# A change to a kernel

A Trainium2 kernel in Tile for eight cores. Each change is traced through the code before it is run; then its result is given, and at the end why.

## The inputs

From the reference program:

~~~python
D_MODEL = 1024
BATCH = 1
SEQ = 256
DEPTH = 2
N_A_LAYERS = DEPTH // 2
N_B_LAYERS = DEPTH - N_A_LAYERS
D_FF = 4 * D_MODEL
NORM_EPS = 1e-6
CHUNK = 128
SGU_WIDTH = D_MODEL
SGU_GROUPS = 8
SGU_GROUP_DIM = SGU_WIDTH // SGU_GROUPS
N_HEADS = 16
N_KV_HEADS = 4
HEADS_PER_GROUP = N_HEADS // N_KV_HEADS
HEAD_DIM = D_MODEL // N_HEADS
CMP_BLOCK = 32
CMP_STRIDE = 16
CMP_HIDDEN = 4 * HEAD_DIM
SEL_BLOCK = 64
N_SELECT = 16
WINDOW = 512
Q_BLOCK = 16
N_BRANCH = 3
FORCE_SCORE = 1e4
kernel_name = 'yoco_gmlp_nsa_hybrid'
_drawn_inputs = setup_float32
def setup_float32(seed: int = 0) -> dict:
    key = jax.random.key(0)
    ks = jax.random.split(key, 32)
    f32 = jnp.float32
    D = D_MODEL
    n = lambda k, shape, s: jax.random.normal(k, shape, f32) * s
    HD = N_HEADS * HEAD_DIM
    return {
        'x': n(ks[0], (BATCH, SEQ, D), 1.0),
        'c': n(ks[1], (BATCH, D), 1.0),
        'ada_w': n(ks[2], (DEPTH, D, 6 * D), D ** -0.5),
        'ada_b': n(ks[3], (DEPTH, 6 * D), 0.05),
        'norm_g': 1.0 + n(ks[4], (DEPTH, 4, D), 0.1),
        'a_w_in': n(ks[5], (N_A_LAYERS, D, 2 * SGU_WIDTH), D ** -0.5),
        'a_ln_g': 1.0 + n(ks[6], (N_A_LAYERS, SGU_WIDTH), 0.1),
        'a_ln_b': n(ks[7], (N_A_LAYERS, SGU_WIDTH), 0.05),
        'a_w_s': n(ks[8], (N_A_LAYERS, SGU_GROUPS, CHUNK, CHUNK), CHUNK ** -0.5),
        'a_b_s': 1.0 + n(ks[9], (N_A_LAYERS, SGU_GROUPS, CHUNK), 0.1),
        'a_w_out': n(ks[10], (N_A_LAYERS, SGU_WIDTH, D), SGU_WIDTH ** -0.5),
        'kv_ada_w': n(ks[11], (D, 2 * D), D ** -0.5),
        'kv_ada_b': n(ks[12], (2 * D,), 0.05),
        'kv_norm_g': 1.0 + n(ks[13], (D,), 0.1),
        'kv_w': n(ks[14], (D, 2 * N_BRANCH * N_KV_HEADS * HEAD_DIM), D ** -0.5),
        'cmp_pos': n(ks[15], (2, CMP_BLOCK, HEAD_DIM), 0.5),
        'cmp_w1': n(ks[16], (2, CMP_BLOCK * HEAD_DIM, CMP_HIDDEN), (CMP_BLOCK * HEAD_DIM) ** -0.5),
        'cmp_b1': n(ks[17], (2, CMP_HIDDEN), 0.05),
        'cmp_w2': n(ks[18], (2, CMP_HIDDEN, HEAD_DIM), CMP_HIDDEN ** -0.5),
        'cmp_b2': n(ks[19], (2, HEAD_DIM), 0.05),
        'b_w_in': n(ks[20], (N_B_LAYERS, D, HD + N_BRANCH * N_HEADS), D ** -0.5),
        'b_w_out': n(ks[21], (N_B_LAYERS, HD, D), HD ** -0.5),
        'ff_w_in': n(ks[22], (DEPTH, D, D_FF), D ** -0.5),
        'ff_w_out': n(ks[23], (DEPTH, D_FF, D), D_FF ** -0.5),
    }
def setup_float32(seed=0):
    import zlib
    import numpy as np
    out = dict(_drawn_inputs(seed))
    spreads = {}
    factors = {'a_ln_b': 3.981, 'cmp_b1': 6.759, 'cmp_b2': 3.673}
    for name, (base, spread) in spreads.items():
        noise = np.random.default_rng([zlib.crc32(name.encode()), seed]).standard_normal(out[name].shape)
        drawn = base * np.exp(spread * noise) if base else spread * noise
        out[name] = __import__('jax').numpy.asarray(drawn.astype(out[name].dtype))
    for name, factor in factors.items():
        out[name] = (out[name] * factor).astype(out[name].dtype)
    return out
def setup_inputs():
    return {k: jnp.asarray(v).astype(jnp.bfloat16) for k, v in setup_float32(0).items()}
~~~

## The kernel

This version passes the check below.

~~~python
import math
from concourse import mybir
from concourse.replica_groups import (
    PhysicalAddress,
    get_dma_mask_from_physical,
    logical_to_physical_core_id,
)
import concourse.bass as bass
AF = mybir.ActivationFunctionType
ALU = mybir.AluOpType
AX = mybir.AxisListType
BF = mybir.dt.bfloat16
F32 = mybir.dt.float32
GROUPS = [list(range(8))]
ALL = ("core_a", "core_b", "hbm")
EPS = 1e-6
NEG = -1e30
def input_shard_spec():
    return {
        "c": (None, ALL),
        "ada_w": (None, ALL, None),
        "kv_ada_w": (ALL, None),
        "a_ln_g": (None, ALL),
        "a_ln_b": (None, ALL),
        "a_w_s": (None, ALL, None, None),
        "a_b_s": (None, ALL, None),
        "a_w_out": (None, ALL, None),
        "b_w_out": (None, ALL, None),
        "ff_w_in": (None, None, ALL),
        "ff_w_out": (None, ALL, None),
        "cmp_pos": ("hbm", None, None),
        "cmp_w1": ("hbm", None, None),
        "cmp_b1": ("hbm", None),
        "cmp_w2": ("hbm", None, None),
        "cmp_b2": ("hbm", None),
    }
def kernel(tc, ins, outs):
    nc = tc.nc
    out = outs[0]
    V, S, G, T = nc.vector, nc.scalar, nc.gpsimd, nc.tensor
    vpid = nc.vector.partition_id()
    with tc.sbuf_pool(name="w", bufs=1) as wp, tc.sbuf_pool(name="a", bufs=1) as sp, \
            tc.sbuf_pool(name="big", bufs=2) as bp, \
            tc.psum_pool(name="ps", bufs=5) as pa, tc.psum_pool(name="pt", bufs=2) as pb, \
            tc.psum_pool(name="pw", bufs=1) as pw, tc.manual_schedule():
        def sb(name, shape, dt=BF):
            return sp.tile(shape, dt, name=name)
        def big(name, shape, dt=BF):
            return bp.tile(shape, dt, name=name)
        def acc(shape, dt=F32):
            return pa.tile(shape, dt, name="acc")
        def acc2(shape, dt=F32):
            return pb.tile(shape, dt, name="tp")
        def after(i, dep):
            if dep is not None:
                tc.add_manual_dep(i.ins, dep.ins.name, mybir.DependencyInfo(
                    mybir.DependencyClass.Sync, mybir.DependencyReason.DATA), reason="paced load")
        def dma(dst, src, dep=None, eng=None):
            after((eng or nc.sync).dma_start(out=dst, in_=src), dep)
        def wt(name, shape, dt=BF):
            return wp.tile(shape, dt, name=name)
        def coll(outs_, n):
            return tc.collective(replica_groups=GROUPS, shared_outs=outs_, sems=n)
        c_sb = wt("c_sb", [128, 1])
        dma(c_sb[:], ins["c"].rearrange("o p -> p o"))
        ada0 = wt("ada0", [128, 6144])
        dma(ada0[:, 0:1024], ins["ada_w"][0, :, 0:1024], eng=nc.scalar)
        S.preload_act_table_set("natural_log_exp_and_others")
        dma(ada0[:, 1024:2048], ins["ada_w"][0, :, 1024:2048])
        xa = wt("xa", [128, 2, 1024])
        dma(xa[:, 0], ins["x"][0, 0:128, :])
        dma(xa[:, 1], ins["x"][0, 128:256, :])
        vrow = wt("vrow", [23, 1024])
        dma(vrow[0:8], ins["norm_g"].rearrange("l q d -> (l q) d"), eng=nc.scalar)
        dma(vrow[8:20], ins["ada_b"].rearrange("l (q d) -> (l q) d", d=1024), eng=nc.scalar)
        pid = nc.sync.partition_id()
        grp = pid // 2
        half = pid % 2
        awin = wt("awin", [128, 8, 256])
        awv = ins["a_w_in"][0].rearrange("(p c) f -> p c f", c=8)
        dma(awin[:, 0:4, 128:256], awv[:, 0:4, bass.ds(1024 + 128 * pid, 128)])
        ones = sb("ones", [128, 256])
        V.memset(ones[:], 1.0)
        zer = sb("zer", [128, 128])
        V.memset(zer[:], 0.0)
        ident = sb("ident", [128, 128])
        G.affine_select(out=ident[:], in_=ones[:, 0:128], pattern=[[-1, 128]], compare_op=ALU.is_equal, fill=0.0,
                        base=0, channel_multiplier=1)
        cmask = sb("cmask", [128, 128])
        cmask2 = sb("cmask2", [128, 2, 256])
        V.memset(cmask2[:], 0.0)
        frow = sb("frow", [128, 512])
        krow = sb("krow", [128, 3, 2, 64])
        vrow_ = sb("vrow_", [128, 128])
        qrow = sb("qrow", [128, 134])
        kc2 = sb("kc2", [128, 2, 16])
        for z in (kc2, frow, krow, vrow_, qrow):
            V.memset(z[:], 0.0)
        xmask = sb("xmask", [128, 2, 16])
        dma(vrow[20:22], ins["kv_ada_b"].rearrange("(q d) -> q d", d=1024), eng=G)
        dma(vrow[22:23], ins["kv_norm_g"].rearrange("(o d) -> o d", o=1), eng=G)
        ws = wt("ws", [128, 128])
        lng = wt("lng", [128, 128])
        lnb = wt("lnb", [1, 128])
        bs = wt("bs", [1, 128])
        epst = sb("epst", [128, 1], F32)
        V.memset(epst[:], EPS)
        le8 = sb("le8", [128, 1], F32)
        V.memset(le8[:], math.log(8.0 * EPS))
        cT = sb("cT", [128, 16])
        V.memset(cT[:], 0.0)
        warm_ps = pw.tile([128, 512], F32, name="warm")
        def warm(n):
            for _ in range(n):
                T.matmul(warm_ps[:, 0:256], lhsT=ones[:, 0:128], rhs=ones[:], start=True, stop=True)
        ce = sb("ce", [128, 1], F32)
        S.activation(ce[:], c_sb[:], AF.Exp, scale=-1.0)
        V.tensor_scalar(out=ce[:], in0=ce[:], scalar1=1.0, scalar2=None, op0=ALU.add)
        V.reciprocal(out=ce[:], in_=ce[:])
        cact16 = sb("cact16", [128, 16])
        V.tensor_tensor(out=cact16[:], in0=ce[:].broadcast_to([128, 16]), in1=c_sb[:].broadcast_to([128, 16]), op=ALU.mult)
        cact = cact16[:, 0:1]
        def mods_mm(name, srcs):
            n = 8 * len(srcs)
            ps = acc2([128, n, 16])
            for i, w in enumerate(srcs):
                if i:
                    warm(2)
                for k in range(8):
                    T.matmul(ps[:, 8 * i + k], lhsT=w[:, k::8], rhs=cact16[:], start=True, stop=True)
            part = sb(name + "p", [128, n], F32)
            ci = V.tensor_copy(out=part[:], in_=ps[:, :, 0])
            ev = sb(name + "e", [128, 8, n], F32)
            return part, ev, ci
        def mods_sum(name, ev, n, biases):
            m = sb(name, [128, n], F32)
            V.tensor_reduce(out=m[:], in_=ev[:].rearrange("p r f -> p f r"), axis=AX.X, op=ALU.add)
            for lo, q0, nq in biases:
                V.tensor_tensor(out=m[:, lo:lo + 8 * nq].rearrange("p (q c) -> p q c", c=8),
                                in0=m[:, lo:lo + 8 * nq].rearrange("p (q c) -> p q c", c=8),
                                in1=vt[:, :, q0:q0 + nq].rearrange("p c q -> p q c"), op=ALU.add)
            return m
        def scale_of(name, sc, q):
            s = sb(name, [128, 8], F32)
            V.scalar_tensor_tensor(out=s[:], in0=sc, scalar=1.0, in1=vt[:, :, q], op0=ALU.add, op1=ALU.mult)
            return s
        def gate_of(name, gm, q):
            s = sb(name, [128, 8], F32)
            V.tensor_tensor(out=s[:], in0=gm, in1=vt[:, :, q], op=ALU.mult)
            return s
        def bcopy(name, src):
            s = sb(name, [128, 8])
            V.tensor_copy(out=s[:], in_=src)
            return s
        def ada(w, q):
            return w[:, 1024 * q:1024 * q + 1024]
        warm(12)
        m0ap, m0ae, ci = mods_mm("m0a", [ada(ada0, 0), ada(ada0, 1)])
        with coll([m0ae[:]], 1) as cc:
            inc = cc.remote_dma_broadcast_einops(m0ae[:], m0ap[:], remote_sem=cc.sems[0], repeat="R p f -> S p R f")
            cc.wait_inc(cc.sems[0], inc, acquire=[m0ae[:]])
        dma(ws[:], ins["a_w_s"][0, 0], eng=G)
        dma(lng[:], ins["a_ln_g"][:, :].broadcast_to([128, 128]), eng=G)
        dma(lnb[:], ins["a_ln_b"][:, :], eng=G)
        dma(bs[:], ins["a_b_s"][0], eng=G)
        G.affine_select(out=cmask[:], in_=zer[:], pattern=[[-1, 128]], compare_op=ALU.is_ge, fill=NEG,
                        base=0, channel_multiplier=1)
        for k in range(2):
            G.affine_select(out=xmask[:, k, :], in_=zer[:, 0:16], pattern=[[-16, 16]], compare_op=ALU.is_ge,
                            fill=NEG, base=128 * k - 31, channel_multiplier=1)
        G.memset(xmask[:, :, 15:16], -1e29)
        dma(awin[:, 4:8, 128:256], awv[:, 4:8, bass.ds(1024 + 128 * pid, 128)], dep=ci)
        dma(awin[:, :, 0:128], awv[:, :, bass.ds(128 * pid, 128)], dep=ci)
        for q in range(2, 6):
            dma(ada0[:, 1024 * q:1024 * q + 1024], ins["ada_w"][0, :, 1024 * q:1024 * q + 1024], dep=ci)
        xtok = wt("xtok", [32, 1024])
        dma(xtok[:], ins["x"][0, bass.ds(32 * pid, 32), :])
        def rstd(dst, src, scale):
            S.activation(dst, src, AF.Ln, bias=epst[0:dst.shape[0], :], scale=scale)
            S.activation(dst, dst, AF.Exp, scale=-0.5)
        ssx = sb("ssx", [128, 2, 2], F32)
        rx = sb("rx", [128, 2], F32)
        xn = sb("xn", [128, 2, 1024])
        scr = sb("scr", [128, 512])
        scr2 = sb("scr2", [128, 512])
        vt = sb("vt", [128, 8, 23])
        warm(3)
        pvt = acc2([128, 8, 24], BF)
        for c in range(8):
            T.transpose(pvt[:, c, 0:23], vrow[:, c::8], ident[0:23, 0:23])
        for k in range(2):
            S.activation(scr[:], xa[:, k, 0:512], AF.Square, accum_out=ssx[:, k, 0:1])
            V.scalar_tensor_tensor(out=scr2[:], in0=xa[:, k, 512:1024], scalar=1.0, in1=xa[:, k, 512:1024],
                                   op0=ALU.mult, op1=ALU.mult, accum_out=ssx[:, k, 1:2])
            V.tensor_tensor(out=rx[:, k:k + 1], in0=ssx[:, k, 0:1], in1=ssx[:, k, 1:2], op=ALU.add)
        V.tensor_copy(out=vt[:], in_=pvt[:, :, 0:23])
        for k in range(2):
            rstd(rx[:, k:k + 1], rx[:, k:k + 1], 1.0 / 1024)
        S.preload_act_table_set("gelu_apprx_tanh_and_others")
        V.tensor_scalar(out=xn[:, 0], in0=xa[:, 0], scalar1=rx[:, 0:1], scalar2=None, op0=ALU.mult)
        V.tensor_scalar(out=xn[:, 1], in0=xa[:, 1], scalar1=rx[:, 1:2], scalar2=None, op0=ALU.mult)
        m0a = mods_sum("m0a", m0ae, 16, [(0, 8, 2)])
        s_0 = scale_of("s_0", m0a[:, 8:16], 0)
        sh_0 = m0a[:, 0:8]
        hT = sb("hT", [128, 8, 256])
        warm(8)
        tps = [acc([128, 2, 256], BF) for _ in range(4)]
        for k in range(2):
            for c in range(8):
                T.transpose(tps[c // 2][:, c % 2, 128 * k:128 * k + 128], xn[:, k, c::8], ident[:])
        for c in range(8):
            tp = tps[c // 2][:, c % 2]
            if c in (4, 5, 7):
                S.activation(hT[:, c], tp, AF.Identity, bias=sh_0[:, c:c + 1], scale=s_0[:, c:c + 1])
            else:
                V.tensor_scalar(out=hT[:, c], in0=tp, scalar1=s_0[:, c:c + 1], scalar2=sh_0[:, c:c + 1],
                                op0=ALU.mult, op1=ALU.add)
        pv = [acc([128, 128]) for _ in range(2)]
        pu = acc([128, 256])
        for c in (0, 1, 2, 4, 3, 5, 6, 7):
            for k in range(2):
                T.matmul(pv[k][:], lhsT=hT[:, c, 128 * k:128 * k + 128], rhs=awin[:, c, 128:256],
                         start=(c == 0), stop=(c == 7))
        for c in range(8):
            T.matmul(pu[:], lhsT=awin[:, c, 0:128], rhs=hT[:, c], start=(c == 0), stop=(c == 7))
        vg = sb("vg", [128, 2, 128], F32)
        st = sb("st", [128, 2, 6], F32)
        for k in range(2):
            S.activation(vg[:, k], pv[k][:], AF.Gelu_apprx_tanh)
            sti = V.bn_stats(out=st[:, k], in_=vg[:, k])
        ste = sb("ste", [128, 8, 12], F32)
        cm = coll([ste[:]], 1)
        cc = cm.__enter__()
        inc = cc.remote_dma_broadcast_einops(ste[:], st[:].rearrange("p k s -> p (k s)"), remote_sem=cc.sems[0],
                                             repeat="R p f -> S p R f")
        uT = sb("uT", [128, 256])
        S.activation(uT[:], pu[:], AF.Gelu_apprx_tanh)
        S.preload_act_table_set("natural_log_exp_and_others")
        cc.wait_inc(cc.sems[0], inc, acquire=[ste[:]])
        cm.__exit__(None, None, None)
        awout = wt("awout", [128, 1024])
        dma(awout[:], ins["a_w_out"][0], dep=sti)
        w1a = wt("w1", [128, 8, 512])
        w2a = wt("w2", [128, 4, 1024])
        def ff_loads(w1, w2, l):
            a = ins["ff_w_in"][l].rearrange("(p c) f -> p c f", c=8)
            b = ins["ff_w_out"][l].rearrange("(c p) f -> p c f", p=128)
            return ([(w1[:, 2 * i:2 * i + 2], a[:, 2 * i:2 * i + 2]) for i in range(4)],
                    [(w2[:, i], b[:, i]) for i in range(4)])
        l1a, l2a = ff_loads(w1a, w2a, 0)
        for d, s_ in l1a:
            dma(d, s_, dep=sti)
        wsm = sb("wsm", [128, 128])
        G.affine_select(out=wsm[:], in_=ws[:], pattern=[[-1, 128]], compare_op=ALU.is_ge, fill=0.0,
                        base=0, channel_multiplier=1)
        for b in range(2):
            V.tensor_copy(out=cmask2[:, b, 128:256], in_=cmask[:])
        vsel = sb("vsel", [128, 8, 16])
        V.memset(vsel[:], 0.0)
        vsel2 = sb("vsel2", [128, 16])
        V.tensor_copy(out=vsel2[:], in_=vsel[:, bass.ds((vpid // 2) * 2, 1), :].rearrange("p o f -> p (o f)"))
        warm(8)
        tpw = acc2([128, 128], BF)
        T.transpose(tpw[:], wsm[:], ident[:])
        wT = sb("wT", [128, 128])
        V.tensor_copy(out=wT[:], in_=tpw[:])
        tpx = acc2([128, 8, 32], BF)
        for c in range(8):
            T.transpose(tpx[:, c], xtok[:, c::8], ident[0:32, 0:32])
        x0 = sb("x0", [128, 8, 32], F32)
        m0bp = sb("m0bp", [128, 24], F32)
        pmo = acc2([128, 24])
        def m0b_mm(qs_):
            for q in qs_:
                for k in range(8):
                    T.matmul(pmo[:, 8 * q + k:8 * q + k + 1], lhsT=ada(ada0, 2 + q)[:, k::8], rhs=cact,
                             start=True, stop=True)
        prs = acc([1, 128])
        T.matmul(prs[:], lhsT=ones[:, 0:1], rhs=wT[:], start=True, stop=True)
        m0b_mm([0, 1])
        rs = sb("rs", [1, 128])
        mv = sb("mv", [128, 2, 2], F32)
        for k in range(2):
            V.bn_aggr(out=mv[:, k], in_=ste[:, :, 6 * k:6 * k + 6])
        V.tensor_copy(out=rs[:], in_=prs[:])
        rv = sb("rv", [128, 2], F32)
        vc = sb("vc", [128, 2, 128])
        wr = sb("wr", [128, 2, 128])
        gm = sb("gm", [128, 256])
        rstd(rv[:], mv[:, :, 1], 1.0)
        pm = [acc([128, 128]) for _ in range(2)]
        for k in range(2):
            T.matmul(pm[k][:], lhsT=lnb[:], rhs=rs[:], start=True, stop=False)
            T.matmul(pm[k][:], lhsT=ones[0:1, 0:128], rhs=bs[:], start=False, stop=False)
        for k in range(2):
            V.scalar_tensor_tensor(out=vc[:, k], in0=vg[:, k], scalar=mv[:, k, 0:1], in1=lng[:],
                                   op0=ALU.subtract, op1=ALU.mult)
        for k in range(2):
            rvi = V.tensor_scalar(out=wr[:, k], in0=wT[:], scalar1=rv[:, k:k + 1], scalar2=None, op0=ALU.mult)
            T.matmul(pm[k][:], lhsT=vc[:, k], rhs=wr[:, k], start=False, stop=True)
        V.tensor_copy(out=x0[:], in_=tpx[:])
        for k in range(2):
            V.tensor_tensor(out=gm[:, 128 * k:128 * k + 128], in0=uT[:, 128 * k:128 * k + 128], in1=pm[k][:],
                            op=ALU.mult)
        m0b_mm([2])
        S.copy(out=m0bp[:], in_=pmo[:])
        warm(3)
        M0 = {}
        m0be = sb("m0be", [128, 8, 24], F32)
        def m0b_fin():
            m0b = mods_sum("m0b", m0be, 24, [(0, 10, 3)])
            M0["sh2"] = bcopy("sh2_0", m0b[:, 8:16])
            M0["g1"] = gate_of("g1_0", m0b[:, 0:8], 1)
            M0["s2"] = scale_of("s2_0", m0b[:, 16:24], 2)
        def rs_stage(name, lhs, rhs, nwarm, early=None, fin=None, late=None, filler=None, tail=None):
            yb = big("yb", [128, 4, 8, 2, 32])
            ye = big("ye", [128, 4, 8, 64])
            n = len(lhs)
            cm = coll([ye[:]] + [x[1][:] for x in (early, late) if x], 6)
            cc = cm.__enter__()
            def exchange(x, i):
                return cc.remote_dma_broadcast_einops(x[1][:], x[0][:], remote_sem=cc.sems[i],
                                                      repeat="R p f -> S p R f")
            if early:
                einc = exchange(early, 5)
            incs = []
            regs = {}
            info = {}
            def mm(j, ks=range(n)):
                if j not in regs:
                    regs[j] = acc([128, 8, 32])
                for k in ks:
                    T.matmul(regs[j][:], lhsT=lhs[k][:, j::8], rhs=rhs[k], start=(k == 0), stop=(k == n - 1))
            def evac(j):
                d = yb[:, j // 2, :, j % 2, :]
                if j % 2 == 0:
                    info["v"] = V.tensor_copy(out=d, in_=regs[j][:])
                else:
                    info["last"] = S.copy(out=d, in_=regs[j][:])
                    incs.append(cc.remote_dma_broadcast_einops(
                        ye[:, j // 2], yb[:, j // 2].rearrange("p s j t -> p s (j t)"), remote_sem=cc.sems[j // 2],
                        rearrange="R p S f -> S p R f"))
            if n > 1:
                for j in range(3):
                    mm(j, range(n - 1))
                for j in range(3):
                    mm(j, [n - 1])
                    evac(j)
            for j in range(3 if n > 1 else 0, 8):
                mm(j)
                evac(j)
            if tail:
                tail(info["last"])
            warm(nwarm)
            if early:
                cc.wait_inc(cc.sems[5], einc, acquire=[early[1][:]])
                fin()
            ys = []
            for q in range(4):
                cc.wait_inc(cc.sems[q], incs[q], acquire=[ye[:, q]])
                if q % 2 == 0:
                    ys.append(acc([128, 4, 32]))
                for r in range(8):
                    T.matmul(ys[-1][:, 2 * (q % 2):2 * (q % 2) + 2, :], lhsT=ident[:],
                             rhs=ye[:, q, r, :], start=(r == 0), stop=(r == 7))
                if filler:
                    filler(q)
                if late and q == 1:
                    late[2]()
                    pinc = exchange(late, 4)
            if late:
                cc.wait_inc(cc.sems[4], pinc, acquire=[late[1][:]])
            cm.__exit__(None, None, None)
            return ys, info
        def bc(t, h):
            return t[:, 4 * h:4 * h + 4].unsqueeze(2).broadcast_to([128, 4, 32])
        def resid(name, ys, gg_fn, xo, e4=None, v_mid=None, pe_mid=None, last=False):
            sq = sb(name + "sq", [128, 8, 32])
            for h in range(2):
                S.activation(sq[:, 4 * h:4 * h + 4], ys[h][:], AF.Square)
            warm(2)
            p = acc2([128, 32])
            if e4 is not None:
                T.matmul(p[:], lhsT=ones[:, 0:128], rhs=e4[:], start=True, stop=False)
            for j in range(8):
                T.matmul(p[:], lhsT=ones[:, 0:128], rhs=sq[:, j, :], start=(j == 0 and e4 is None), stop=(j == 7))
            gg = gg_fn()
            gy = sb(name + "gy", [128, 8, 32], F32)
            for h in range(2):
                V.tensor_tensor(out=gy[:, 4 * h:4 * h + 4], in0=ys[h][:], in1=bc(gg, h), op=ALU.mult)
            r1 = sb(name + "r1", [128, 32], F32)
            if e4 is None:
                S.activation(r1[:], p[:], AF.Ln, bias=epst[:], scale=1.0 / 1024)
            else:
                S.activation(r1[:], p[:], AF.Ln, scale=1.0 / 1024)
            S.activation(r1[:], r1[:], AF.Exp, scale=-0.5)
            if v_mid:
                v_mid()
            if pe_mid:
                pe_mid()
            xs = sb(name + "xs", [128, 8, 32])
            for h in range(2):
                hs = slice(4 * h, 4 * h + 4)
                V.tensor_tensor(out=gy[:, hs], in0=gy[:, hs],
                                in1=r1[:].unsqueeze(1).broadcast_to([128, 4, 32]), op=ALU.mult)
            for h in range(2):
                hs = slice(4 * h, 4 * h + 4)
                li = V.tensor_tensor(out=xs[:, hs], in0=gy[:, hs], in1=xo[:, hs], op=ALU.add)
            if last:
                return xs, li
            return gy, xs, li
        PR = {}
        def gather(name, gy, xs, xo, attn, fold, nwarm, part=None):
            xe = big("xe", [128, 8, 8, 32]) if attn else big("xe", [128, 4, 8, 2, 32])
            rinv = sb(name + "ri", [128, 32])
            rie = sb(name + "rie", [128, 8, 32])
            r2 = sb(name + "r2", [128, 32], F32) if attn else None
            r2e = sb(name + "r2e", [128, 8, 32], F32) if attn else None
            ev = sb(name + "ev", [128, 8, 16], F32) if attn else None
            cm = coll([xe[:], rie[:]] + ([r2e[:], ev[:]] if attn else []), 7 if attn else 5)
            cc = cm.__enter__()
            incs = [0] * 4
            if attn:
                pinc = cc.remote_dma_broadcast_einops(ev[:], part[:], remote_sem=cc.sems[6], repeat="R p f -> S p R f")
                for j in range(8):
                    incs[j // 2] += cc.remote_dma_broadcast_einops(xe[:, j], xs[:, j], remote_sem=cc.sems[j // 2],
                                                                   repeat="R p f -> S p R f")
            else:
                for q in range(4):
                    incs[q] = cc.remote_dma_broadcast_einops(
                        xe[:, q].rearrange("p r j t -> p r (j t)"), xs[:, 2 * q:2 * q + 2].rearrange("p j t -> p (j t)"),
                        remote_sem=cc.sems[q], repeat="R p f -> S p R f")
            sq = sb(name + "sq2", [128, 8, 32])
            S.activation(sq[:], xs[:], AF.Square)
            if attn:
                S.copy(out=krow[0:1], in_=PR["k"][:, 0:192].rearrange("o (u d) -> o u d", u=3).unsqueeze(2)
                       .broadcast_to([1, 3, 2, 64]))
                warm(3)
            p = acc2([128, 32])
            for j in range(8):
                T.matmul(p[:], lhsT=ones[:, 0:128], rhs=sq[:, j, :], start=(j == 0), stop=(j == 7))
            L = sb(name + "L", [128, 32], F32)
            S.activation(L[:], p[:], AF.Ln, bias=epst[:], scale=1.0 / 1024)
            Li = S.activation(rinv[:], L[:], AF.Exp, scale=0.5)
            e4 = None
            if attn:
                S.activation(r2[:], L[:], AF.Exp, scale=-0.5)
            inc = cc.remote_dma_broadcast_einops(rie[:], rinv[:], remote_sem=cc.sems[4], repeat="R p f -> S p R f")
            if attn:
                inc2 = cc.remote_dma_broadcast_einops(r2e[:], r2[:], remote_sem=cc.sems[5], repeat="R p f -> S p R f")
            if attn:
                cc.wait_inc(cc.sems[6], pinc, acquire=[ev[:]])
            for i in range(4):
                cc.wait_inc(cc.sems[i], incs[i], acquire=[xe[:, 2 * i:2 * i + 2] if attn else xe[:, i]])
            cc.wait_inc(cc.sems[4], inc, acquire=[rie[:]])
            if attn:
                cc.wait_inc(cc.sems[5], inc2, acquire=[r2e[:]])
            cm.__exit__(None, None, None)
            row = fold(ev) if attn else fold()
            warm(nwarm)
            if not attn:
                e4 = sb(name + "e4", [128, 32])
                S.activation(e4[:], L[:], AF.Exp, scale=2.0, bias=le8[:])
            xx = sb(name + "x", [128, 8, 32], F32)
            return xe, rie, r2e, e4, xx, row, Li
        def row_mm(w1, sh, js):
            for j in js:
                T.matmul(warm_ps[0:1, :], lhsT=sh[:, j:j + 1], rhs=w1[:, j], start=(j == 0), stop=(j == 7))
        def ff_fold(w1, w1s, s, js):
            for j in js:
                V.tensor_scalar(out=w1s[:, j], in0=w1[:, j], scalar1=s[:, j:j + 1], scalar2=None, op0=ALU.mult)
        def ff_pre(w1, M, l, adal):
            w1s = wt("w1s", [128, 8, 512])
            g2p = sb(f"g2p{l}", [128, 8], F32)
            g2e = sb(f"g2e{l}", [128, 8, 8], F32)
            st_ = {}
            def v_mid():
                ff_fold(w1, w1s, M["s2"], range(3))
            def pe_mid():
                row_mm(w1, M["sh2"], range(8))
                st_["ps"] = acc2([128, 8])
                for k in range(8):
                    T.matmul(st_["ps"][:, k:k + 1], lhsT=ada(adal, 5)[:, k::8], rhs=cact, start=True, stop=True)
            def fold():
                ff_fold(w1, w1s, M["s2"], range(3, 8))
                S.copy(out=frow[0:1, :], in_=warm_ps[0:1, :])
                S.copy(out=g2p[:], in_=st_["ps"][:])
                return w1s
            def g2_fin():
                m = mods_sum(f"g2m{l}", g2e, 8, [(0, 13 + 6 * l, 1)])
                M["g2"] = gate_of(f"g2_{l}", m[:], 3 + 4 * l)
            return v_mid, pe_mid, fold, (g2p, g2e), g2_fin
        def ff(name, xe, rie, w1s, w2, nwarm, filler=None, late=None, early=None, fin=None, tail=None):
            mids = [acc([128, 256]) for _ in range(4)]
            def mm(b, j):
                T.matmul(mids[b][:], lhsT=w1s[:, j, 128 * b:128 * b + 128],
                         rhs=xe[:, j // 2, :, j % 2, :], start=(j == 0), stop=False)
            for j in range(4):
                for b in range(4):
                    mm(b, j)
            act = sb(name + "act", [128, 4, 256])
            rl = sb(name + "rl", [128, 4, 256])
            for b in range(4):
                for j in range(4, 8):
                    mm(b, j)
                T.matmul(mids[b][:], lhsT=frow[:, 128 * b:128 * b + 128], rhs=rie[:].rearrange("p r t -> p (r t)"),
                         start=False, stop=True)
                S.activation(rl[:, b], mids[b][:], AF.Relu)
                V.tensor_tensor(out=act[:, b], in0=rl[:, b], in1=rl[:, b], op=ALU.mult)
            return rs_stage(name, [w2[:, b] for b in range(4)], [act[:, b] for b in range(4)], nwarm, filler=filler, late=late,
                            early=early, fin=fin, tail=tail)
        def residx(xx, gy, xo):
            V.tensor_tensor(out=xx[:], in0=gy[:], in1=xo[:], op=ALU.add)
        ys, info = rs_stage("a", [awout], [gm[:]], 2, early=(m0bp, m0be), fin=m0b_fin)
        ada1 = wt("ada1", [128, 6144])
        kvada = wt("kvada", [128, 2048])
        a1 = [(ada1[:, 1024 * q:1024 * q + 1024], ins["ada_w"][1, :, 1024 * q:1024 * q + 1024]) for q in range(6)]
        for d, s_ in l2a[0:3] + a1[0:1]:
            dma(d, s_, dep=info["last"])
        v_mid, pe_mid, fold, g2x, g2_fin = ff_pre(w1a, M0, 0, ada0)
        gy, xs, li = resid("A", ys, lambda: M0["g1"], x0, v_mid=v_mid, pe_mid=pe_mid)
        xe, rie, _, e4, x1, w1s, Li = gather("A", gy, xs, x0, False, fold, 0)
        dma(*l2a[3], dep=Li)
        for q in range(2):
            dma(kvada[:, 1024 * q:1024 * q + 1024], ins["kv_ada_w"][:, 1024 * q:1024 * q + 1024], dep=Li)
        residx(x1, gy, x0)
        fe = sb("fe", [32, 4, 8, 256])
        for h in range(2):
            V.memset(fe[:, h], 0.0)
        kvl = wt("kvl", [128, 8, 5, 64])
        kvv = ins["kv_w"].rearrange("(p c) f -> p c f", c=8)
        cols = [half * 256 + grp * 64, 512 + grp * 64, 1024 + grp * 64, 768 + grp * 64, 1280 + grp * 64]
        def kv_load(u, dep):
            dma(kvl[:, :, u, :], kvv[:, :, bass.ds(cols[u], 64)], dep=dep)
        bwv = ins["b_w_in"][0].rearrange("(p c) f -> p c f", c=8)
        ql = wt("ql", [128, 8, 128])
        gql = wt("gql", [128, 8, 6])
        for u in range(3):
            kv_load(u, Li)
        dma(*a1[1], dep=Li)
        dma(ql[:, 0:4], bwv[:, 0:4, bass.ds(128 * pid, 128)], dep=Li)
        m1kp = sb("m1kp", [128, 16], F32)
        m1ke = sb("m1ke", [128, 8, 16], F32)
        m1qp = sb("m1qp", [128, 16], F32)
        def m1_mm(dst, ws_):
            pm1 = acc2([128, 16])
            for q, w in enumerate(ws_):
                for k in range(8):
                    T.matmul(pm1[:, 8 * q + k:8 * q + k + 1], lhsT=w[:, k::8], rhs=cact, start=True, stop=True)
            return S.copy(out=dst[:], in_=pm1[:])
        cw1 = wt("cw1", [128, 16, 256])
        cwv = ins["cmp_w1"][0].rearrange("(c p) f -> p c f", p=128)
        def f0_tail(i):
            dma(cw1[:, 0:2], cwv[:, 0:2], dep=i)
        def m1k_mm():
            ci = m1_mm(m1kp, (ada(kvada, 0), ada(kvada, 1)))
            dma(ql[:, 4:8], bwv[:, 4:8, bass.ds(128 * pid, 128)], dep=ci)
            for q in (2, 4):
                dma(cw1[:, q:q + 2], cwv[:, q:q + 2], dep=ci)
        def f0_fill(q):
            if q == 2:
                warm(2)
        ys, info = ff("f0", xe, rie, w1s, w2a, 0, f0_fill, late=(m1kp, m1ke, m1k_mm), early=g2x, fin=g2_fin,
                      tail=f0_tail)
        cw2 = wt("cw2", [128, 2, 64])
        cpos = wt("cpos", [32, 64])
        cb1 = wt("cb1", [128, 2])
        cb2 = wt("cb2", [128, 1])
        bwout = wt("bwout", [128, 1024])
        dma(cpos[:], ins["cmp_pos"][0], dep=info["last"])
        kvw = wt("kvw", [128, 8, 384])
        qs = wt("qs", [128, 8, 128])
        gqs = wt("gqs", [128, 8, 6])
        M1 = {}
        def kvdup(u):
            for d in range(2):
                V.tensor_copy(out=kvw[:, :, 128 * u + 64 * d:128 * u + 64 * d + 64], in_=kvl[:, :, u, :])
        def m1k_fin():
            m = mods_sum("m1k", m1ke, 16, [(0, 20, 2)])
            M1["shkv"] = bcopy("sh_kv", m[:, 0:8])
            M1["skv"] = scale_of("s_kv", m[:, 8:16], 22)
        def l1_rows():
            m1_mm(m1qp, (ada(ada1, 0), ada(ada1, 1)))
            warm(3)
            PR["k"] = acc2([1, 192])
            for j in range(8):
                T.matmul(PR["k"][:], lhsT=M1["shkv"][:, j:j + 1], rhs=kvl[:, j, 0:3].rearrange("p u d -> p (u d)"),
                         start=(j == 0), stop=(j == 7))
        for u in range(3):
            kvdup(u)
        gy, xs, li = resid("B", ys, lambda: M0["g2"], x1, e4=e4, v_mid=m1k_fin, pe_mid=l1_rows)
        xb = sb("xb", [128, 16, 16])
        def l1_pre(ev):
            m = mods_sum("m1q", ev, 16, [(0, 14, 2)])
            M1["sh1"] = bcopy("sh_1", m[:, 0:8])
            M1["s1"] = scale_of("s_1", m[:, 8:16], 4)
            pp = acc2([64, 32], BF)
            T.transpose(pp[:], cpos[:], ident[0:32, 0:32])
            ppv = pp[:].rearrange("d (o two) -> d two o", two=2)
            S.copy(out=xb[0:64, :, 15], in_=ppv[:, 0, :])
            S.copy(out=xb[64:128, :, 15], in_=ppv[:, 1, :])
            for j in range(8):
                S.activation(qs[:, j], ql[:, j], AF.Copy, scale=M1["s1"][:, j:j + 1])
        xe, rie, r2e, _, x2, _, Li = gather("B", gy, xs, x1, True, l1_pre, 0, m1qp)
        for q in (6, 11):
            dma(cw1[:, q:q + 5], cwv[:, q:q + 5], dep=Li)
        dma(cb1[:], ins["cmp_b1"][0].rearrange("(c p) -> p c", p=128), dep=Li)
        dma(cw2[:], ins["cmp_w2"][0].rearrange("(c p) f -> p c f", p=128), dep=Li)
        for k in range(2):
            dma(cb2[64 * k:64 * k + 64, :], ins["cmp_b2"].rearrange("o p -> p o"), dep=Li)
        dma(gql[:], bwv[:, :, bass.ds(1024 + 6 * pid, 6)], dep=Li)
        for u in (3, 4):
            kv_load(u, Li)
        for d, s_ in a1[2:4]:
            dma(d, s_, dep=Li)
        w1b = wt("w1", [128, 8, 512])
        w2b = wt("w2", [128, 4, 1024])
        l1b, l2b = ff_loads(w1b, w2b, 1)
        riv = rie[:].rearrange("p r t -> p (r t)")
        r2v = r2e[:].rearrange("p r t -> p (r t)")
        hk = sb("hT", [128, 8, 256])
        def xj(j):
            return xe[:, j].rearrange("p r t -> p (r t)")
        for j in range(8):
            V.tensor_scalar(out=hk[:, j], in0=xj(j), scalar1=M1["skv"][:, j:j + 1], scalar2=None, op0=ALU.mult)
        def proj(w, rhs, rw, ps=None):
            ps = ps or acc([128, 256])
            for j in range(8):
                T.matmul(ps[:], lhsT=w(j), rhs=rhs(j), start=(j == 0), stop=False)
            T.matmul(ps[:], lhsT=rw, rhs=riv, start=False, stop=True)
            return ps
        def kvp(u):
            return proj(lambda j: kvw[:, j, 128 * u:128 * u + 128], lambda j: hk[:, j],
                        krow[:, u].rearrange("o d f -> o (d f)"))
        qT = sb("qT", [128, 256])
        ks = sb("ks", [128, 256])
        kw = sb("kw", [128, 256])
        rc = sb("rc", [128, 2], F32)
        rcn = sb("rcn", [128, 2], F32)
        rscr = sb("rscr", [128, 128], F32)
        pr2 = acc([1, 128])
        for j in range(8):
            T.matmul(pr2[:], lhsT=M1["sh1"][:, j:j + 1], rhs=ql[:, j], start=(j == 0), stop=(j == 7))
        S.copy(out=qrow[0:1, 0:128], in_=pr2[:])
        praw = kvp(0)
        for u in range(2):
            ps_ = slice(64 * u, 64 * u + 64)
            for z in range(2):
                def blk(a_):
                    return a_[ps_, 16 * z:16 * z + 240].rearrange("p (n e two) -> p e n two", two=2, e=8)[:, :, :, u]
                V.tensor_tensor(out=xb[ps_, 8 * z:8 * z + 8, 0:15], in0=blk(praw), in1=blk(r2v), op=ALU.mult)
        pks = kvp(1)
        V.tensor_tensor(out=ks[:], in0=pks[:], in1=r2v, op=ALU.mult)
        pq = proj(lambda j: qs[:, j], xj, qrow[:, 0:128])
        V.scalar_tensor_tensor(out=qT[:], in0=pq[:], scalar=0.125, in1=r2v, op0=ALU.mult, op1=ALU.mult)
        cw2d = wt("cw2d", [128, 2, 128])
        G.tensor_copy(out=cw2d[:, :, 0:64], in_=cw2[:])
        G.tensor_copy(out=cw2d[:, :, 64:128], in_=cw2[:])
        phid = acc2([128, 2, 16])
        for hh in range(2):
            for o in range(16):
                T.matmul(phid[:, hh], lhsT=cw1[:, o, 128 * hh:128 * hh + 128], rhs=xb[:, o],
                         start=(o == 0), stop=(o == 15))
        hb = sb("hb", [128, 2], F32)
        V.tensor_tensor(out=hb[:], in0=phid[:, :, 15], in1=cb1[:], op=ALU.add)
        hz = sb("hz", [128, 2, 15], F32)
        V.tensor_tensor(out=hz[:], in0=phid[:, :, 0:15], in1=hb[:].unsqueeze(2).broadcast_to([128, 2, 15]), op=ALU.add)
        hq = sb("hq", [128, 2, 15], F32)
        V.scalar_tensor_tensor(out=hq[:], in0=hz[:], scalar=0.044715 * 1.5957691216057308, in1=hz[:],
                               op0=ALU.mult, op1=ALU.mult)
        V.scalar_tensor_tensor(out=hq[:], in0=hq[:], scalar=1.5957691216057308, in1=hz[:],
                               op0=ALU.add, op1=ALU.mult)
        S.activation(hq[:], hq[:], AF.Exp, scale=-1.0)
        S.activation(hq[:], hq[:], AF.Ln, bias=1.0)
        S.activation(hq[:], hq[:], AF.Exp, scale=-1.0)
        for k in range(2):
            V.scalar_tensor_tensor(out=rscr[:], in0=r2v[:, 128 * k:128 * k + 128], scalar=1.0, in1=ident[:],
                                   op0=ALU.mult, op1=ALU.mult, accum_out=rc[:, k:k + 1])
        V.tensor_scalar(out=rcn[:], in0=rc[:], scalar1=-1.0, scalar2=None, op0=ALU.mult)
        SC = {}
        def prefill(k, h):
            nk = 128 * (k + 1)
            SC[k, h] = acc([128, 2, nk])
            T.matmul(SC[k, h][:], lhsT=ident[:], rhs=cmask2[:, :, 256 - nk:256], start=True, stop=False)
        den = sb("den", [128, 2, 2, 3], F32)
        nmx = sb("nmx", [128, 2, 2, 3], F32)
        sg = sb("sg", [128, 2, 2, 3], F32)
        sg2 = sb("sg2", [128, 2, 2, 3], F32)
        dg = sb("dg", [128, 2, 2, 3, 128])
        P = {}
        PT = {}
        def score(k, h):
            nk = 128 * (k + 1)
            hp = slice(64 * h, 64 * h + 64)
            for b, kt in enumerate((ks, kw)):
                T.matmul(SC[k, h][:, b], lhsT=qT[hp, 128 * k:128 * k + 128], rhs=kt[hp, 0:nk], start=False, stop=(b == 1))
        def smax(k, h):
            return V.tensor_reduce(out=nmx[:, k, h, 1:3], in_=SC[k, h][:], axis=AX.X, op=ALU.max, negate=True)
        def sexp(k, h):
            p = sb(f"p{k}{h}", [128, 2, 128 * (k + 1)])
            for b in range(2):
                S.activation(p[:, b], SC[k, h][:, b], AF.Exp, bias=nmx[:, k, h, b + 1:b + 2],
                             accum_out=den[:, k, h, b + 1:b + 2])
            P[k, h] = p
        def gain(k):
            V.reciprocal(out=sg[:, k, :, 1:3], in_=den[:, k, :, 1:3])
            V.tensor_tensor(out=sg[:, k, :, 1:3], in0=sg[:, k, :, 1:3], in1=gtv[:, k, :, 1:3], op=ALU.mult)
        def diag(k, h, E=V, bs=(1, 2)):
            for b in bs:
                E.tensor_scalar(out=dg[:, k, h, b], in0=ident[:], scalar1=sg[:, k, h, b:b + 1], scalar2=None,
                                op0=ALU.mult)
        def ptrans(k, h, eng):
            pt = acc([128, 2, k + 1, 128])
            for b in range(2):
                for kb in range(k + 1):
                    T.matmul(pt[:, b, kb], lhsT=P[k, h][:, b, 128 * kb:128 * kb + 128], rhs=dg[:, k, h, b + 1],
                             start=True, stop=True)
            PT[k, h] = sb(f"pt{k}{h}", [128, 2, k + 1, 128])
            if eng is None:
                return lambda: S.copy(out=PT[k, h][:], in_=pt[:])
            if eng == 0:
                V.tensor_copy(out=PT[k, h][:], in_=pt[:])
            else:
                S.copy(out=PT[k, h][:], in_=pt[:])
        prefill(0, 0)
        prefill(0, 1)
        pkw = kvp(2)
        V.tensor_tensor(out=kw[:], in0=pkw[:], in1=r2v, op=ALU.mult)
        hid = sb("hid", [128, 2, 15])
        G.tensor_tensor(out=hid[:], in0=hq[:], in1=hz[:], op=ALU.mult)
        V.tensor_tensor(out=gqs[:], in0=gql[:], in1=M1["s1"][:].unsqueeze(2).broadcast_to([128, 8, 6]), op=ALU.mult)
        prefill(1, 0)
        prefill(1, 1)
        pgr = acc2([1, 6])
        for j in range(8):
            T.matmul(pgr[:], lhsT=M1["sh1"][:, j:j + 1], rhs=gql[:, j], start=(j == 0), stop=(j == 7))
        S.copy(out=qrow[0:1, 128:134], in_=pgr[:])
        score(0, 0)
        smi = smax(0, 0)
        for d, s_ in [(bwout[:], ins["b_w_out"][0])] + a1[4:6]:
            dma(d, s_, dep=smi)
        sexp(0, 0)
        score(0, 1)
        smax(0, 1)
        score(1, 0)
        pc = acc2([128, 15])
        for hh in range(2):
            T.matmul(pc[:], lhsT=cw2d[:, hh], rhs=hid[:, hh], start=(hh == 0), stop=(hh == 1))
        V.tensor_scalar(out=cT[:, 0:15], in0=pc[:], scalar1=cb2[:], scalar2=None, op0=ALU.add)
        ce8 = sb("ce8", [128, 8, 16])
        cm = coll([ce8[:]], 1)
        cc = cm.__enter__()
        inc = cc.remote_dma_broadcast_einops(ce8[:], cT[:], remote_sem=cc.sems[0], repeat="R p f -> S p R f")
        cc.wait_inc(cc.sems[0], inc, acquire=[ce8[:]])
        cm.__exit__(None, None, None)
        sexp(0, 1)
        smax(1, 0)
        score(1, 1)
        smax(1, 1)
        gt = sb("gt", [128, 2, 6], F32)
        gtv = gt[:].rearrange("p k (h b) -> p k h b", h=2)
        pg = acc2([128, 2, 6])
        for k in range(2):
            for j in range(8):
                T.matmul(pg[:, k], lhsT=xj(j)[:, 128 * k:128 * k + 128], rhs=gqs[:, j],
                         start=(j == 0), stop=False)
            T.matmul(pg[:, k], lhsT=riv[:, 128 * k:128 * k + 128], rhs=qrow[:, 128:134], start=False, stop=True)
        for k in range(2):
            S.activation(gt[:, k], pg[:, k], AF.Exp, scale=rcn[:, k:k + 1])
        sexp(1, 0)
        sexp(1, 1)
        pr = acc2([1, 128])
        for j in range(8):
            T.matmul(pr[:], lhsT=M1["shkv"][:, j:j + 1], rhs=kvl[:, j, 3:5, :].rearrange("p u d -> p (u d)"),
                     start=(j == 0), stop=(j == 7))
        V.tensor_copy(out=vrow_[0:1], in_=pr[:])
        pvv = acc([128, 2, 128])
        for k in range(2):
            for j in range(8):
                T.matmul(pvv[:, k], lhsT=hk[:, j, 128 * k:128 * k + 128],
                         rhs=kvl[:, j, 3:5, :].rearrange("p u d -> p (u d)"), start=(j == 0), stop=False)
            T.matmul(pvv[:, k], lhsT=riv[:, 128 * k:128 * k + 128], rhs=vrow_[:], start=False, stop=True)
        V.tensor_scalar(out=gt[:], in0=gt[:], scalar1=1.0, scalar2=None, op0=ALU.add)
        V.reciprocal(out=gt[:], in_=gt[:])
        gain(0)
        vct = sb("vct", [64, 16])
        for h in range(2):
            hp = slice(64 * h, 64 * h + 64)
            kci = V.tensor_copy(out=kc2[hp, h], in_=ce8[hp, bass.ds((vpid // 2) * 2, 1), :].rearrange("p o f -> p (o f)"))
        V.tensor_copy(out=vct[:], in_=ce8[0:64, bass.ds((vpid // 2) * 2 + 1, 1), :].rearrange("p o f -> p (o f)"))
        for d, s_ in l1b[0:2]:
            dma(d, s_, dep=kci)
        diag(0, 0)
        diag(0, 1)
        scc = acc2([128, 2, 2, 16])
        T.matmul(scc[:], lhsT=ident[:], rhs=xmask[:].unsqueeze(2).broadcast_to([128, 2, 2, 16]), start=True, stop=False)
        for k in range(2):
            T.matmul(scc[:, k], lhsT=qT[:, 128 * k:128 * k + 128], rhs=kc2[:], start=False, stop=(k == 1))
        pcm = sb("pcm", [128, 2, 2, 16], F32)
        cs = sb("cs", [128, 2, 2, 16], F32)
        pcs = sb("pcs", [128, 2, 2, 16])
        V.tensor_reduce(out=nmx[:, :, :, 0], in_=scc[:], axis=AX.X, op=ALU.max, negate=True)
        V.tensor_tensor(out=cs[:], in0=scc[:], in1=nmx[:, :, :, 0:1].broadcast_to([128, 2, 2, 16]), op=ALU.add)
        S.activation(pcm[:], cs[:], AF.Exp)
        vv = sb("vv", [128, 2, 128])
        for k in range(2):
            S.activation(vv[:, k], pvv[:, k], AF.Copy, scale=rc[:, k:k + 1])
        pmo = acc2([128, 24])
        def m1b_mm(qs_):
            for q in qs_:
                for k in range(8):
                    T.matmul(pmo[:, 8 * q + k:8 * q + k + 1], lhsT=ada(ada1, 2 + q)[:, k::8], rhs=cact,
                             start=True, stop=True)
        warm(2)
        m1b_mm([0, 1])
        ptrans(0, 0, 1)
        ptrans(0, 1, 1)
        pvc = pa.tile([16, 64], BF, name="acc")
        T.transpose(pvc[:], vct[:], ident[0:64, 0:64])
        warm(4)
        gain(1)
        diag(1, 0, bs=(1,))
        V.tensor_reduce(out=den[:, :, :, 0], in_=pcm[:], axis=AX.X, op=ALU.add)
        diag(1, 0, bs=(2,))
        V.reciprocal(out=sg2[:, :, :, 0], in_=den[:, :, :, 0])
        diag(1, 1, bs=(1,))
        V.tensor_tensor(out=sg2[:, :, :, 0], in0=sg2[:, :, :, 0], in1=gtv[:, :, :, 0], op=ALU.mult)
        diag(1, 1, bs=(2,))
        V.tensor_tensor(out=pcs[:], in0=pcm[:], in1=sg2[:, :, :, 0:1].broadcast_to([128, 2, 2, 16]), op=ALU.mult)
        ptrans(1, 0, 1)
        ptrans(1, 1, 0)
        vcm = sb("vcm", [16, 64])
        S.copy(out=vcm[:], in_=pvc[:])
        ptcs = sb("ptcs", [16, 2, 2, 128])
        ptc = acc2([16, 2, 2, 128])
        for k in range(2):
            for h in range(2):
                T.matmul(ptc[:, k, h], lhsT=pcs[:, k, h], rhs=ident[:], start=True, stop=True)
        S.copy(out=ptcs[:], in_=ptc[:])
        oT = sb("oT", [128, 256])
        po = {}
        def pv(k, h):
            po[k, h] = acc([128, 128])
            for b in range(2):
                for kb in range(k + 1):
                    T.matmul(po[k, h][64 * h:64 * h + 64, :], lhsT=vv[:, kb, 64 * b:64 * b + 64],
                             rhs=PT[k, h][:, b, kb], start=(b == 0 and kb == 0), stop=False)
        pv(0, 0)
        pv(0, 1)
        m1b_mm([2])
        m1be = sb("m1be", [128, 8, 24], F32)
        m1bp = sb("m1bp", [128, 24], F32)
        S.copy(out=m1bp[:], in_=pmo[:])
        pv(1, 0)
        pv(1, 1)
        for k in range(2):
            for h in range(2):
                T.matmul(po[k, h][64 * h:64 * h + 64, :], lhsT=vcm[:], rhs=ptcs[:, k, h], start=False, stop=True)
            V.tensor_copy(out=oT[0:64, 128 * k:128 * k + 128], in_=po[k, 0][0:64, :])
            S.copy(out=oT[64:128, 128 * k:128 * k + 128], in_=po[k, 1][64:128, :])
        warm(3)
        M1b = {}
        def m1b_fin():
            m1b = mods_sum("m1b", m1be, 24, [(0, 16, 3)])
            M1b["g1"] = gate_of("g1_1", m1b[:, 0:8], 5)
            M1b["sh2"] = bcopy("sh2_1", m1b[:, 8:16])
            M1b["s2"] = scale_of("s2_1", m1b[:, 16:24], 6)
        ys, info = rs_stage("b", [bwout], [oT[:]], 4, early=(m1bp, m1be), fin=m1b_fin)
        for d, s_ in l1b[2:4] + l2b[0:2]:
            dma(d, s_, dep=info["last"])
        residx(x2, gy, x1)
        v_mid, pe_mid, fold, g2x, g2_fin = ff_pre(w1b, M1b, 1, ada1)
        gy, xs, li = resid("C", ys, lambda: M1b["g1"], x2, v_mid=v_mid, pe_mid=pe_mid)
        xe, rie, _, e4, x3, w1s, Li = gather("C", gy, xs, x2, False, fold, 0)
        for d, s_ in l2b[2:4]:
            dma(d, s_, dep=Li)
        residx(x3, gy, x2)
        for h in range(2, 4):
            V.memset(fe[:, h], 0.0)
        ys, info = ff("f1", xe, rie, w1s, w2b, 0, f0_fill, early=g2x, fin=g2_fin)
        xs, li = resid("D", ys, lambda: M1b["g2"], x3, e4=e4, last=True)
        pf = [acc2([32, 4, 128], BF) for _ in range(2)]
        for j in range(8):
            T.transpose(pf[j // 4][:, j % 4], xs[:, j, :], ident[:])
        fin = sb("fin", [32, 4, 32, 8])
        fv = fin[:].rearrange("t h p j -> t j h p")
        with coll([fe[:]], 4) as cc:
            for h in range(4):
                V.tensor_copy(out=fv[:, 0:4, h], in_=pf[0][:, :, 32 * h:32 * h + 32])
                S.copy(out=fv[:, 4:8, h], in_=pf[1][:, :, 32 * h:32 * h + 32])
            for arm in tc.SwitchCoreId([mybir.EngineType.Pool], n=128):
                r = arm.logical % 8
                first = arm.logical - r
                phys = [logical_to_physical_core_id(first + k) for k in range(8)]
                to = PhysicalAddress.from_phys(phys[0])
                masks = [get_dma_mask_from_physical(k, phys[0]) for k in phys]
                for h in range(4):
                    cc.remote_dma(fe[:, h, r, :], fin[:, h].rearrange("t p j -> t (p j)"), remote_sem=cc.sems[h],
                                  pid=to.pnc, routing_id=to.rid, dma_engine_mask=masks[r])
                if r == 0:
                    for h in range(4):
                        cc.wait_inc(cc.sems[h], sum(bin(m).count("1") for m in masks), acquire=[fe[:, h]])
        ov = out[0].rearrange("(r t) d -> t r d", t=32)
        for h in range(4):
            (nc.sync if h % 2 == 0 else nc.scalar).dma_start(out=ov[:, :, 256 * h:256 * h + 256], in_=fe[:, h])
~~~

## The check

Each version is built for the chip and then run in the instruction-level simulator with its race detector on. The run must end, and the outputs must be finite and agree with the reference within bounds. A version can fail by a data race, a semaphore race, a deadlock, NaN or inf, wrong values, a read of memory that it has not written, or a refusal by the build. The simulator fills memory that was never written with NaN and refuses most reads of bytes that still belong to an earlier tile. Tile gives a tile its slot at its first write; tiles of one tag take their slots in the order in which the code first writes them, while other ready work may be reordered; a deadlock over slots is found when the kernel is built.

## Change 1, to the kernel above

~~~diff
--- before.py
+++ after.py
@@ -277,24 +277,24 @@
                              start=True, stop=True)
         prs = acc([1, 128])
         T.matmul(prs[:], lhsT=ones[:, 0:1], rhs=wT[:], start=True, stop=True)
-        m0b_mm([0, 1])
+        m0b_mm([0])
         rs = sb("rs", [1, 128])
         mv = sb("mv", [128, 2, 2], F32)
         for k in range(2):
             V.bn_aggr(out=mv[:, k], in_=ste[:, :, 6 * k:6 * k + 6])
-        V.tensor_copy(out=rs[:], in_=prs[:])
         rv = sb("rv", [128, 2], F32)
         vc = sb("vc", [128, 2, 128])
         wr = sb("wr", [128, 2, 128])
         gm = sb("gm", [128, 256])
         rstd(rv[:], mv[:, :, 1], 1.0)
+        for k in range(2):
+            V.scalar_tensor_tensor(out=vc[:, k], in0=vg[:, k], scalar=mv[:, k, 0:1], in1=lng[:],
+                                   op0=ALU.subtract, op1=ALU.mult)
+        V.tensor_copy(out=rs[:], in_=prs[:])
         pm = [acc([128, 128]) for _ in range(2)]
         for k in range(2):
             T.matmul(pm[k][:], lhsT=lnb[:], rhs=rs[:], start=True, stop=False)
             T.matmul(pm[k][:], lhsT=ones[0:1, 0:128], rhs=bs[:], start=False, stop=False)
-        for k in range(2):
-            V.scalar_tensor_tensor(out=vc[:, k], in0=vg[:, k], scalar=mv[:, k, 0:1], in1=lng[:],
-                                   op0=ALU.subtract, op1=ALU.mult)
         for k in range(2):
             rvi = V.tensor_scalar(out=wr[:, k], in0=wT[:], scalar1=rv[:, k:k + 1], scalar2=None, op0=ALU.mult)
             T.matmul(pm[k][:], lhsT=vc[:, k], rhs=wr[:, k], start=False, stop=True)
@@ -302,9 +302,9 @@
         for k in range(2):
             V.tensor_tensor(out=gm[:, 128 * k:128 * k + 128], in0=uT[:, 128 * k:128 * k + 128], in1=pm[k][:],
                             op=ALU.mult)
-        m0b_mm([2])
+        m0b_mm([1, 2])
         S.copy(out=m0bp[:], in_=pmo[:])
-        warm(3)
+        warm(1)
         M0 = {}
         m0be = sb("m0be", [128, 8, 24], F32)
         def m0b_fin():
@@ -799,7 +799,9 @@
         pcm = sb("pcm", [128, 2, 2, 16], F32)
         cs = sb("cs", [128, 2, 2, 16], F32)
         pcs = sb("pcs", [128, 2, 2, 16])
+        V.reciprocal(out=sg[:, 1, :, 1:3], in_=den[:, 1, :, 1:3])
         V.tensor_reduce(out=nmx[:, :, :, 0], in_=scc[:], axis=AX.X, op=ALU.max, negate=True)
+        V.tensor_tensor(out=sg[:, 1, :, 1:3], in0=sg[:, 1, :, 1:3], in1=gtv[:, 1, :, 1:3], op=ALU.mult)
         V.tensor_tensor(out=cs[:], in0=scc[:], in1=nmx[:, :, :, 0:1].broadcast_to([128, 2, 2, 16]), op=ALU.add)
         S.activation(pcm[:], cs[:], AF.Exp)
         vv = sb("vv", [128, 2, 128])
@@ -818,7 +820,6 @@
         pvc = pa.tile([16, 64], BF, name="acc")
         T.transpose(pvc[:], vct[:], ident[0:64, 0:64])
         warm(4)
-        gain(1)
         diag(1, 0, bs=(1,))
         V.tensor_reduce(out=den[:, :, :, 0], in_=pcm[:], axis=AX.X, op=ALU.add)
         diag(1, 0, bs=(2,))
~~~

### Trace

1. Hunks in order.
 - `m0b_mm([0, 1])` becomes `m0b_mm([0])`: PE writes to `pmo`, tag `tp`.
 - The copy `rs` from `prs` moves below `rstd` and below the two `vc` operations. Those `vc` operations move up above the `pm` matmuls (tag `acc`).
 - `m0b_mm([2])` becomes `m0b_mm([1, 2])`, just before `S.copy(out=m0bp[:], in_=pmo[:])`; `warm(3)` becomes `warm(1)`, bank `warm_ps`.
 - The two instructions of `gain(1)` are written out around the `nmx` reduce: `sg[:, 1, :, 1:3]` from `den` and `gtv`.
 - `gain(1)` is removed before `diag(1, 0, bs=(1,))`.

2. Are all 24 columns of `pmo` written before they are read? The loop writes column `8*q+k` from `ada(ada0, 2+q)`. Call `[0]` fills 0 to 7, from `ada0` columns 2048 to 3071. Call `[1, 2]` fills 8 to 15 and 16 to 23, from columns 3072 to 5119. These lie inside the loads `for q in range(2, 6)`, which cover 2048 to 6143. The copy to `m0bp` follows both calls, so no column is left as NaN.

3. Does splitting the calls spoil accumulation in that bank? Each matmul has `start=True, stop=True` and owns one column. The Trainium skill's PSUM page says that a first matmul clears bits over the bank and leaves the data in place. No column accumulates, so columns 0 to 7 keep their values through the later starts.

4. Do the `tp` slots still turn over? There are two: `tpw`, `tpx`, then `pmo` in the order of first writes. `pmo` needs `tpw` released, by `V.tensor_copy(out=wT[:], in_=tpw[:])`, which precedes it. `pmo` is first written by `m0b_mm([0])`, still before `tpx` is read into `x0`, which takes no third slot. The next `tp` tile is `p` in `resid`, after both readers. Nothing waits backwards.

5. Do the moved `vc` operations read finished data? They read `vg` (gelu output, already read by `bn_stats`), `mv[:, k, 0:1]` (written by `bn_aggr` just above) and `lng` (loaded on the Pool queue far above). Only the mean is read, so `rstd` is no input. `vc` is allocated above the moved lines. `gm` and `wr` are untouched. Operands are SBUF and start at partition 0.

6. Is there a cycle from delaying `rs`? Vector order is now `bn_aggr` 0 and 1, `vc` 0 and 1, copy `rs`, then `wr` 0 and 1. PE order is `prs`, eight `pmo` matmuls, then the `pm` matmuls, whose first uses `rhs=rs[:]`. The `rs` copy needs only `prs`, which PE issues earlier. `vc` needs nothing from those PE instructions. `wr` needs `rv` from the Scalar engine, which needs `mv`. Each edge points to something earlier, so this closes.

7. Does `pm` find slots, and does its accumulation hold? `prs` has its reader ahead of the first `pm` write in code. The earlier `acc` tiles `tps`, `pv`, `pu` were all evacuated before; at most `prs` and two `pm` tiles contend for five slots. In each `pm[k]`, `lnb` starts, `bs` follows, `vc` by `wr` stops. The moved PE calls do not enter those banks, since `pmo` is another tile.

8. Does `warm(1)` remove anything consumed? `warm` writes `warm_ps[:, 0:256]`, which no one reads until `row_mm` restarts it with `start=(j == 0)` over all 512 columns. It carries no value.

9. Are the inputs of the early gain ready? `den[:, 1, h, 1:3]` is written by `accum_out` in `sexp(1, 0)` and `sexp(1, 1)`, both printed above the first `vvv` work and well above `scc`. `gtv` is final after `V.reciprocal(out=gt[:], in_=gt[:])`, also above, as `gain(0)` there already relies on it. `sexp(1, *)` needs `smax(1, *)`, earlier on Vector, so Vector waiting for Scalar makes no loop.

10. Does the early write to `sg[:, 1]` hit a live value? `diag(0, *)` reads only `sg[:, 0]`. `diag(1, *)` comes later and is the sole reader. The compressed branch uses `sg2`, and writes `den[..., 0]`, not columns 1 to 2. The multiply follows the reciprocal on Vector with a reduce between; a semaphore for the dependence is Tile's work. The expressions match the body of `gain` with `k=1`, so the removal drops nothing, and the multiply is not applied twice.

11. Correction to step 9: the name after "first" there is `vv`, and the ordering argument stands without it.

12. No semaphore count, shape, allocation or collective changes. The riskiest new access is the early reciprocal of `den[:, 1, :, 1:3]`, closed by `sexp(1, 1)` standing above it with all its own inputs earlier. The version should finish with the same values.

Verdict before the run: it passes the check (chance of passing: 96 in 100).

### Result

The version passed the check.

## Why change 1 passed

A near version read memory that it had not written, or went out of bounds:

~~~text
concourse.bass_interp.WorkerFailure: Worker process crashed during simulation: 1 (exit code 1)
Worker 1 raised RuntimeError: Attempt to read data for sbuf tensor rs_397 (id: 56) accessed memory that's uninitialized
~~~

From that version to this one:

~~~diff
--- before.py
+++ after.py
@@ -288,12 +288,12 @@
         gm = sb("gm", [128, 256])
         rstd(rv[:], mv[:, :, 1], 1.0)
-        pm = [acc([128, 128]) for _ in range(2)]
-        for k in range(2):
-            T.matmul(pm[k][:], lhsT=lnb[:], rhs=rs[:], start=True, stop=False)
-            T.matmul(pm[k][:], lhsT=ones[0:1, 0:128], rhs=bs[:], start=False, stop=False)
         for k in range(2):
             V.scalar_tensor_tensor(out=vc[:, k], in0=vg[:, k], scalar=mv[:, k, 0:1], in1=lng[:],
                                    op0=ALU.subtract, op1=ALU.mult)
         V.tensor_copy(out=rs[:], in_=prs[:])
+        pm = [acc([128, 128]) for _ in range(2)]
+        for k in range(2):
+            T.matmul(pm[k][:], lhsT=lnb[:], rhs=rs[:], start=True, stop=False)
+            T.matmul(pm[k][:], lhsT=ones[0:1, 0:128], rhs=bs[:], start=False, stop=False)
         for k in range(2):
             rvi = V.tensor_scalar(out=wr[:, k], in0=wT[:], scalar1=rv[:, k:k + 1], scalar2=None, op0=ALU.mult)
~~~

The change sends the copy of `prs` into `rs` below `rstd` and below the two `vc` operations. `rs` has one writer, `V.tensor_copy(out=rs[:], in_=prs[:])`, and it is the `rhs` of `T.matmul(pm[k][:], lhsT=lnb[:], rhs=rs[:], start=True, stop=False)` for both k. The place that could most easily have broken is therefore whether the `pm` block moved with the copy. It did: here the copy stands directly above `pm = [acc([128, 128]) for _ in range(2)]`, so both matmuls follow the write and depend on it.

The near version had the copy in the same place but left the `pm` block above it. Its run says `sbuf tensor rs_397` "accessed memory that's uninitialized". The differing lines only move the block, so the `pm` matmuls are the readers. Dependencies are taken from accesses already traced; a reader written above the only writer has no write to wait for. That the order of the code decides this follows from the code and the message; the result here confirms that the reverse order passes.

The late copy closes no loop: it needs only `prs`, which the tensor engine issues before the `pm` matmuls. The early `gain(1)` lines read `den` and `gtv` written above them, and the split `m0b_mm` calls still fill all 24 columns before `S.copy(out=m0bp[:], in_=pmo[:])`.

On a chip. No chip run of this version is shown, and a pass in the simulator leaves that open.

The trace in hindsight. The forecast was right. Step 6 decided it: it sets the `rs` copy ahead of the `pm` matmuls and after `prs`, though it asked about a cycle and not about write before read, which is what the near version broke. Step 12 names the `den` reciprocal as the riskiest access; the near run shows `rs` to be the one with a demonstrated failure.

Step 9 is false in "above the first `vvv` work": no such name is printed; step 11 corrects it to `vv`. Step 10 is false in "the sole reader": the multiply itself reads `sg[:, 1, :, 1:3]` as `in0`, after the reciprocal writes it. The recounts hold: 8 plus 16 columns make 24, and `ada0` 2048 to 5119 lies within the loads. The result settles the slot and cycle doubts of steps 4, 6 and 7 for this check.

To carry over. When a change moves the only write of a tile down past other work, check that every reader of that tile, here the `pm` matmuls on `rs`, moved below it too, and that the write needs nothing issued after those readers.
